# A change to a kernel

A Trainium2 kernel in raw Bass. Each change is traced through the code before it is run; then its result is given, and at the end why.

## The inputs

From the reference program:

~~~python
D_MODEL = 1024
BATCH = 1
SEQ = 512
DEPTH = 1
DEC_BATCH = 8
DEC_SEQ = 4
PAST_LEN = 4096
PAGE_SIZE = 128
S5_WIDTH = D_MODEL // 2
S5_GROUP = 16
S5_GROUPS = S5_WIDTH // S5_GROUP
S5_STATE = 64
MLA_HEADS = 8
QK_NOPE = 64
QK_ROPE = 32
V_DIM = 64
Q_LORA = 384
KV_LORA = 256
ROPE_BASE = 10000.0
Q_BLOCK = 128
D_FF = 2816
NORM_EPS = 1e-6
IN_WIDTH = S5_WIDTH + Q_LORA + KV_LORA + QK_ROPE + 2 * D_MODEL
SPLITS = (S5_WIDTH, S5_WIDTH + Q_LORA, S5_WIDTH + Q_LORA + KV_LORA,
          S5_WIDTH + Q_LORA + KV_LORA + QK_ROPE, S5_WIDTH + Q_LORA + KV_LORA + QK_ROPE + D_MODEL)
kernel_name = "hybrid_s5_mla_macaron_step"
~~~

The reference program's inputs, by name, type and shape:

~~~text
x_prompt: float32 [1, 512, 1024]
x_sample: float32 [8, 4, 1024]
cache_latent: float32 [1, 320, 128, 256]
cache_k_rope: float32 [1, 320, 128, 32]
state_ssm_re: float32 [1, 8, 32, 64]
state_ssm_im: float32 [1, 8, 32, 64]
page_table: int32 [8, 32]
g_ffn1: float32 [1, 1024]
w_ffn1_gate: float32 [1, 1024, 2816]
w_ffn1_up: float32 [1, 1024, 2816]
w_ffn1_down: float32 [1, 2816, 1024]
g_mix: float32 [1, 1024]
w_in: float32 [1, 1024, 3232]
s5_a_re: float32 [1, 32, 64]
s5_a_im: float32 [1, 32, 64]
s5_log_dt: float32 [1, 32]
s5_b_re: float32 [1, 32, 64, 16]
s5_b_im: float32 [1, 32, 64, 16]
s5_c_re: float32 [1, 32, 16, 64]
s5_c_im: float32 [1, 32, 16, 64]
s5_d: float32 [1, 32, 16]
w_glu: float32 [1, 512, 512]
b_glu: float32 [1, 512]
w_a_out: float32 [1, 512, 1024]
g_q: float32 [1, 384]
w_uq: float32 [1, 384, 8, 96]
g_kv: float32 [1, 256]
w_uk: float32 [1, 256, 8, 64]
w_uv: float32 [1, 256, 8, 64]
w_b_out: float32 [1, 512, 1024]
w_out: float32 [1, 1024, 1024]
g_ffn2: float32 [1, 1024]
w_ffn2_gate: float32 [1, 1024, 2816]
w_ffn2_up: float32 [1, 1024, 2816]
w_ffn2_down: float32 [1, 2816, 1024]
g_final: float32 [1024]
~~~

## The kernel

This version passes the check below. Parts that the changes do not touch are left out, as marked.

~~~python
import math
import numpy as np
import concourse.bass as bass
from concourse import mybir
FP = mybir.dt.float32
FR = mybir.dt.float32r
U32 = mybir.dt.uint32
I32 = mybir.dt.int32
ALU = mybir.AluOpType
ACT = mybir.ActivationFunctionType
AX = mybir.AxisListType
P = 128
D_MODEL, SEQ, DEC_BATCH, DEC_SEQ = 1024, 512, 8, 4
NEW = DEC_BATCH * DEC_SEQ
TOK = SEQ + NEW
HALF = TOK // 2
KC = D_MODEL // P
# ... lines 18 to 20 left out
UC = S5_WIDTH // P
ST = S5_GROUPS * S5_STATE // P
SEG = 128
NSEG = SEQ // SEG
H, NOPE, ROPE, VD = 8, 64, 32, 64
Q_LORA, KV_LORA = 384, 256
QC, LC = Q_LORA // P, KV_LORA // P
# ... lines 28 to 33 left out
UPB = N_PAGES // UNIT
# ... lines 35 to 43 left out
def build(nc, a):
# ... lines 45 to 81 left out
    s5p = new("s5p", [24, ST])
# ... lines 83 to 86 left out
    stat = new("stat", [5, DEC_BATCH * (UPB + 1)])
# ... lines 88 to 112 left out
    RX, RH, RT, RF = 2 * KC * T4, 2 * max(BLOCKS) * T4, 8 * T4, 229344 - rf
    q = inside("q", [H, TOK], FP, rx, 0, RX)
    u = inside("u", [UC, TOK], FP, rh, 0, RH)
    ckv = inside("ckv", [LC, TOK], FP, rh, 4 * T4, RH)
# ... lines 117 to 122 left out
    w_uv = inside("w_uv", [LC, H * VD], FP, rh, 16 * T4 + 12800, RH)
# ... lines 124 to 128 left out
    rq = inside("rq", [TOK], FP, rt, 6 * T4, RT)
# ... lines 130 to 144 left out
    o_t = inside("o_t", [UC, TOK], FP, rt, 4 * T4, RT)
# ... lines 146 to 163 left out
    z_hi = inside("z_hi", [UC, TOK], FR, s5_at, 4 * T4, S5_SIZE)
# ... lines 165 to 173 left out
    olat = inside("olat", [LC, H, NEW], FP, s5_at, 8 * T4 + 5120, S5_SIZE)
# ... lines 175 to 181 left out
    m_hi = inside("m_hi", [KC, TOK], FR, rh, 0, RH)
    m_lo = at("m_lo", [KC, TOK], FR, s5_at)
# ... lines 184 to 194 left out
    (ARE, AIM, LDT, DT, MAG, TH, NTURN, SINT, SHALF, COST, ABR, ABI, DEN, KRE, KIM, TA, TB, NR, C7, NS7, S7) = range(21)
    GU = [2 * n for n in BLOCKS]
    S_MIX = 2 * D_FF // P + 2 * KC
    S_Q = S_MIX + 10
    S_GLU = S_Q + H // 2
# ... lines 200 to 205 left out
    T_GLU = T_Q + H
    T_V = T_GLU + UC
    T_H = T_V + 4
    T_B = T_H + 3 * H
    T_OUT = T_B + 2 * KC
# ... lines 211 to 227 left out
    N_FFN1, N_MIX, N_KV, N_Q, N_FFN2, N_FIN = range(6)
# ... lines 229 to 255 left out
    S = type("Sems", (), sem)
# ... lines 257 to 259 left out
    def _(sp):
# ... lines 261 to 296 left out
        sp.wait_ge(S.tile_done, S_MIX)
# ... lines 298 to 313 left out
        sp.wait_ge(S.tile_done, T_Q)
        load(bw[:, :, :, :], a["b_w"], S.b_in)
        unit(0)
        sp.wait_ge(S.tile_done, T_GLU)
        load(newmask[0:HT, :], a["newmask"], S.mask_in)
        load(n_h0[:, :, :, :], a["h0"], S.h0_in)
        sp.wait_ge(S.evac, T_GLU)
        sp.wait_ge(S.q_done, H)
        for v in range(1, DEC_BATCH * UPB):
            unit(v)
            if v == 3:
                sp.wait_ge(S.kvn_done, LC)
# ... lines 326 to 329 left out
        sp.wait_ge(S.rot_done, ST)
# ... lines 331 to 345 left out
    def _(act):
# ... lines 347 to 351 left out
        def split_hi(s, tiles, i=0, n=None):
# ... lines 353 to 356 left out
            if tiles is not None:
                act.wait_ge(S.tile_done, tiles)
            nc.scalar.copy(w_hi[:, s % 2, 0:n, :], raw[:, s % NRAW, 0:n, :]).then_inc(S.hi_done, 1)
        def split_next(s):
            split_hi(s, last_tile(s - 2) + 1)
# ... lines 362 to 371 left out
        def ffn(s0, t0, f0, norm, g_next, norm_next):
            s, t, f = s0, t0, f0
            for b, nb in enumerate(BLOCKS):
                def gate_up(i, last=False):
                    for r in range(4):
# ... lines 377 to 381 left out
                        if r % 2 == 0:
                            act.wait_ge(S.evac, t + r + 1 + 4 * i)
                            nc.scalar.activation(silu[:, j, :], gate[:, j, :], ACT.Silu).then_inc(S.silu_done, 1)
                        else:
                            act.wait_ge(S.hid_done, f + j + 1 + 2 * i)
                            nc.scalar.copy(hid_hi[:, 2 * i + j, :], hid[:, j, :]).then_inc(S.hidh_done, 1)
# ... lines 388 to 391 left out
                gate_up(nb // 2 - 1, last=True)
# ... lines 393 to 395 left out
                for m in range(KC):
                    split_hi(s + m + 2, t + m + 1)
                    if b == 1:
                        act.wait_ge(S.evac, t + m + 1)
# ... lines 400 to 407 left out
        def s5_parameters():
            act.wait_ge(S.s5_in, 48)
            nc.scalar.activation(s5p[:, DT, :], s5p[:, LDT, :], ACT.Exp).then_inc(S.s5_act, 1)
            act.wait_ge(S.s5_dve, 1)
            nc.scalar.activation(s5p[:, MAG, :], s5p[:, TA, :], ACT.Exp).then_inc(S.s5_act, 1)
            act.wait_ge(S.s5_dve, 2)
            nc.scalar.activation(s5p[:, SINT, :], s5p[:, TH, :], ACT.Sin)
            nc.scalar.activation(s5p[:, SHALF, :], s5p[:, TH, :], ACT.Sin, scale=0.5).then_inc(S.s5_act, 1)
# ... lines 416 to 427 left out
        for i in range(10):
            split_hi(t + i + 2, t + i + 1)
            if i == 0:
                root(N_MIX, 0, D_MODEL)
            if i == 3:
                act.wait_ge(S.evac, t + 3)
                for k in range(LC):
# ... lines 435 to 448 stand in the diff
        act.wait_ge(S.new_nm, 1)
        nc.scalar.activation(p_new[0:HT, :], s_new[0:HT, :], ACT.Exp).then_inc(S.new_exp, 1)
        def unit_exp(v):
            c = column(v)
# ... lines 453 to 455 left out
            nc.scalar.activation(p_n[:, v % 2, :], e[:, v % 2, 0:UJ * PAGE], ACT.Exp, bias=stat[:, 0, c:c + 1],
                                 accum_out=stat[:, 1, c:c + 1]).then_inc(S.un_exp, 1)
            nc.scalar.activation(stat[:, 3, c:c + 1], stat[:, 2, c:c + 1], ACT.Exp)
        unit_exp(0)
        for v in range(DEC_BATCH * UPB):
            act.wait_ge(S.un_t, v + 1)
            if v >= 2:
                act.wait_ge(S.un_pv, v - 1)
# ... lines 464 to 481 stand in the diff
        for i in range(UC):
            for k in (2 * i, 2 * i + 1):
                nc.scalar.activation(xb_hi[:, k, :], h[:, k, :], ACT.Copy, scale=gains[:, G_MIX + k:G_MIX + k + 1]).then_inc(S.xhi_done, 1)
            if i % 2 == 1:
                split_next(S_GLU + i // 2 + 2)
            act.wait_ge(S.evac, T_GLU + i + 1)
# ... lines 488 to 490 left out
        glu_product(UC - 1)
        def turned(n):
# ... lines 493 to 496 left out
            nc.scalar.copy(pt_p[:, n % 2, 0:w], e[:, 2, 0:w]).then_inc(S.pt_done, 1)
        def gates(t, count):
            for x in range(2):
                act.wait_ge(S.evac, t + x + 1)
                nc.scalar.activation(gate_m[:, x, :], gate_m[:, x, :], ACT.Tanh, scale=0.5).then_inc(S.gate_done, 1)
        for n in range(4 * H):
# ... lines 503 to 507 left out
            nc.scalar.activation(p_p[:, n % 2, 0:w], e[:, n % 2, 0:w], ACT.Exp, bias=stat[:, 0, n:n + 1],
                                 accum_out=stat[:, 1, n:n + 1]).then_inc(S.exp_done, 1)
            if n >= 1:
                turned(n - 1)
            if hd % 2 == 0 and i == 2:
                split_next(S_A + 3 * hd // 2 + 2)
            if hd % 2 == 1 and i == 0:
                gates(branch_tile(hd - 1), hd)
                split_next(S_A + 3 * (hd // 2) + 3)
            if hd % 2 == 0 and hd > 0 and i == 0:
                split_next(S_A + 3 * hd // 2 + 1)
        turned(4 * H - 1)
        split_next(S_B + 1)
        act.wait_ge(S.o_done, H)
        for c in range(UC):
            nc.scalar.copy(o_hi[:, c, :], o_t[:, c, :]).then_inc(S.oh_done, 1)
        act.wait_ge(S.kept, 32)
        def merged_hi(m):
            act.wait_ge(S.merged_done, m + 1)
            nc.scalar.activation(m_hi[:, m, :], merged[:, m % 2, :], ACT.Copy, scale=0.5).then_inc(S.mh_done, 1)
        for i in range(KC // 2):
            s, t = S_B + 3 * i, T_B + 4 * i
            split_next(s + 2)
            gates(t, None)
            split_next(s + 3)
# ... lines 533 to 538 left out
        for m in range(KC):
            split_hi(S_OUT + m + 2, T_OUT + m + 1)
            act.wait_ge(S.evac, T_OUT + m + 1)
# ... lines 542 to 546 left out
    def _(pool):
# ... lines 548 to 559 left out
        def ffn(t0, f0, norm_next):
            t, f = t0, f0
            for b, nb in enumerate(BLOCKS):
                with pool.Fori(0, nb // 2) as i:
                    for j in range(2):
                        pool.wait_ge(S.silu_done, f + j + 1 + 2 * i)
                        pool.wait_ge(S.evac, t + 2 * j + 2 + 4 * i)
# ... lines 567 to 575 left out
        def phase_table():
# ... lines 577 to 610 left out
            nc.gpsimd.tensor_scalar(s5p[:, NS7, :], s5e[:, m, 1, :], -1.0, None, ALU.mult).then_inc(S.table_done, 1)
        add_squares(N_FFN1, KC)
        ffn(0, 0, N_MIX)
        pool.wait_ge(S.evac, S_MIX + 1)
        nc.gpsimd.tensor_tensor(ktrig[:, :], kraw[:, :], trig[:, :], ALU.mult).then_inc(S.ktrig_done, 1)
        add_squares(N_KV, LC)
        add_squares(N_Q, QC)
        for hd in range(H):
            pool.wait_ge(S.evac, T_Q + hd + 1)
# ... lines 620 to 626 left out
        def sum_out(j):
            pool.wait_ge(S.bwd_done, j + 1)
# ... lines 629 to 632 left out
            nc.gpsimd.tensor_copy(s5p[:, 22:24, j], s_h[:, j % 2, :, SEQ - 1]).then_inc(S.h_done, 1)
        def gather(v):
            if v >= DEC_BATCH * UPB:
                return
            if v >= NKR:
                pool.wait_ge(S.un_pe, v - NKR + 1)
            for j in range(UJ):
                n = v * UJ + j
                nc.gpsimd.indirect_dma_start(kr[v % NKR][:, j, :], None, a["kr_src"],
                                             bass.IndirectOffsetOnAxis(ap=gidx32[:, n:n + 1].bitcast(U32), axis=0)
                                             ).then_inc(sem["rope_in%d" % (v % NKR)], 16)
        def sample_step(t):
            ar, ai = (s5p[:, x, :].rearrange("p (j o) -> p j o", o=1).to_broadcast([P, ST, DEC_BATCH]) for x in (ABR, ABI))
            now = [n_h[:, :, x, t::DEC_SEQ] for x in range(2)]
            xin = [n_x[:, :, x, t::DEC_SEQ] for x in range(2)]
            kre, kim = (s5p[:, x, :].rearrange("p (j o) -> p j o", o=1).to_broadcast([P, ST, DEC_BATCH]) for x in (KRE, KIM))
# ... lines 649 to 657 left out
            nc.gpsimd.tensor_tensor(n_tmp[:, 2], old[1], ar, ALU.mult)
            link(nc.gpsimd.tensor_tensor(n_tmp[:, 3], old[0], ai, ALU.mult))
            nc.gpsimd.tensor_tensor(n_tmp[:, 0], n_tmp[:, 0], n_tmp[:, 1], ALU.subtract)
            link(nc.gpsimd.tensor_tensor(n_tmp[:, 2], n_tmp[:, 2], n_tmp[:, 3], ALU.add))
            nc.gpsimd.tensor_tensor(now[0], n_tmp[:, 0], xin[0], ALU.add)
# ... lines 663 to 672 stand in the diff
            gather(v)
        pool.wait_ge(S.h0_in, 16)
        for j in range(ST):
            if j == 3:
                pool.wait_ge(S.nx_done, 4)
            if j + 1 < ST:
                sum_in(j + 1)
            sum_out(j)
            gather(2 * j + NKR)
            gather(2 * j + NKR + 1)
# ... lines 683 to 687 left out
        pool.wait_ge(S.h_done, ST)
        for x, (k, hh) in zip((NTURN, TH, SHALF, DEN), ((KRE, 22), (KIM, 23), (KRE, 23), (KIM, 22))):
            ins = nc.gpsimd.tensor_tensor(s5p[:, x, :], s5p[:, k, :], s5p[:, hh, :], ALU.mult)
        link(ins)
        nc.gpsimd.tensor_tensor(s5p[:, 22, :], s5p[:, NTURN, :], s5p[:, TH, :], ALU.subtract)
        nc.gpsimd.tensor_tensor(s5p[:, 23, :], s5p[:, SHALF, :], s5p[:, DEN, :], ALU.add).then_inc(S.h_last, 1)
        pool.wait_ge(S.ny_pe, 1)
        pool.wait_ge(S.y_pe, ST)
        pool.wait_ge(S.h_last, 1)
        for x in range(2):
            ins = nc.gpsimd.tensor_copy(k_h[NOPE:NOPE + ROPE, x, :], krope[NOPE:NOPE + ROPE, 0:SEQ])
        ins.then_inc(S.krope_cp, 1)
        pool.wait_ge(S.krope_cp, 1)
        for m in range(KC):
            pool.wait_ge(S.evac, T_B + 4 * (m // 2) + 2 + m % 2 + 1)
            if m >= 2:
                pool.wait_ge(S.m_ready, m - 1)
# ... lines 705 to 712 left out
    def _(dve):
# ... lines 714 to 718 left out
        def split_lo(s, i=0, n=None):
            if s >= S_END:
                return
            n = slot_chunks(s) if n is None else n
            dve.wait_ge(S.hi_done, s + 1 + 4 * i)
            nc.vector.tensor_tensor(w_lo[:, s % 2, 0:n, :], raw[:, s % NRAW, 0:n, :],
                                    w_hi[:, s % 2, 0:n, :].bitcast(FP), ALU.subtract).then_inc(S.lo_done, 1)
        def scaled_lo(dst, src, g, hi, done, value, inc):
            dve.wait_ge(done, value)
            nc.vector.scalar_tensor_tensor(out=dst, in0=src, scalar=gains[:, g:g + 1], in1=hi.bitcast(FP),
                                           op0=ALU.mult, op1=ALU.subtract).then_inc(inc, 1)
        def inverse(norm, dst, link_it=True):
            dve.wait_ge(S.rms_done, norm + 1)
            ins = nc.vector.reciprocal(dst[:, :], rms[:, :])
            if link_it:
                link(ins)
        def scale_out(t, dst, by, lo=0, hi=P):
            dve.wait_ge(S.tile_done, t + 1)
            nc.vector.tensor_tensor(halves(dst), d[lo:hi, t % 2, :, 0:HALF], halves(by[lo:hi, :]), ALU.mult).then_inc(S.evac, 1)
        def ffn(s0, t0, f0, norm, g_next, x_count):
            s, t = s0, t0
            for b, nb in enumerate(BLOCKS):
                def gate_up(i, last=False):
                    for r in range(4):
# ... lines 743 to 746 left out
                        dve.wait_ge(S.tile_done, t + r + 1 + 4 * i)
                        nc.vector.tensor_tensor(halves(dst), d[:, r % 2, :, 0:HALF], halves(rstd[:, :]), ALU.mult).then_inc(S.evac, 1)
# ... lines 749 to 758 left out
                for m in range(KC):
                    split_lo(s + m + 2)
                    dve.wait_ge(S.tile_done, t + m + 1)
                    nc.vector.scalar_tensor_tensor(out=halves(h[:, m, :]), in0=dtile(t + m), scalar=0.5, in1=halves(h[:, m, :]),
                                                   op0=ALU.mult, op1=ALU.add).then_inc(S.evac, 1)
# ... lines 764 to 766 left out
        def s5_parameters():
            def p(x):
                return s5p[:, x, :]
# ... lines 770 to 773 left out
            link(nc.vector.tensor_tensor(p(TA), p(ARE), p(DT), ALU.mult))
# ... lines 775 to 791 left out
            tt(TA, AIM, AIM, ALU.mult)
            tt(DEN, DEN, TA, ALU.add)
            link(nc.vector.reciprocal(p(DEN), p(DEN)))
            link(nc.vector.tensor_scalar(p(NR), p(ABR), -1.0, None, ALU.add))
            tt(TA, NR, ARE, ALU.mult)
            tt(TB, ABI, AIM, ALU.mult)
            tt(TA, TA, TB, ALU.add)
            tt(KRE, TA, DEN, ALU.mult)
            tt(TA, ABI, ARE, ALU.mult)
            tt(TB, NR, AIM, ALU.mult)
            tt(TA, TA, TB, ALU.subtract)
            tt(KIM, TA, DEN, ALU.mult)
            nc.vector.engine_nop().then_inc(S.s5_dve, 1)
        dve.wait_ge(S.gains_in, 16)
        for k in range(KC):
# ... lines 807 to 809 left out
            if k < 2:
                split_lo(k)
        dve.wait_ge(S.consts_in, 112)
        ffn(0, 0, 0, N_FFN1, G_MIX, KC)
        t = S_MIX
        dests = [kraw, ckv[:, 0, :], ckv[:, 1, :], cq[:, 0, :], cq[:, 1, :], cq[:, 2, :]] + [u[:, c, :] for c in range(UC)]
        for i in range(10):
# ... lines 817 to 822 stand in the diff
                nc.vector.tensor_copy(halves(krope[:, :]), e[:, 0:2, 0:HALF]).then_inc(S.krope_done, 1)
            if i == 6:
                inverse(N_KV, rkv)
# ... lines 826 to 835 stand in the diff
            t = T_Q + hd
            if hd % 2 == 0:
                dve.wait_ge(S.tile_done, t + 1)
            dve.wait_ge(S.tile_done, t + 1)
            if hd >= 2:
                dve.wait_ge(S.q_done, hd - 1)
            nc.vector.tensor_tensor(halves(q[0:NOPE, hd, :]), d[0:NOPE, t % 2, :, 0:HALF], halves(rq[0:NOPE, :]), ALU.mult)
            nc.vector.tensor_tensor(halves(qparts[NOPE:NOPE + ROPE, hd % 2, 0, :]), d[NOPE:NOPE + ROPE, t % 2, :, 0:HALF],
                                    halves(trigq[NOPE:NOPE + ROPE, :]), ALU.mult)
            nc.vector.tensor_tensor(halves(qparts[NOPE:NOPE + ROPE, hd % 2, 1, :]), d[NOPE + ROPE:P, t % 2, :, 0:HALF],
                                    halves(trigq[NOPE + ROPE:P, :]), ALU.mult).then_inc(S.evac, 1)
            if hd % 2 == 1 and hd // 2 + 2 < H // 2:
                split_lo(S_Q + hd // 2 + 2)
# ... lines 849 to 864 left out
        for c in range(LC):
# ... lines 866 to 868 left out
        nc.vector.memset(stat[:, 0, 0::UPB + 1], -MASKED)
        nc.vector.memset(stat[:, 4, 0::UPB + 1], 0.0)
# ... lines 871 to 873 left out
        link(nc.vector.tensor_tensor(s_new[0:HT, :], e[0:HT, 3, 0:DEC_BATCH * NEW], newmask[0:HT, :], ALU.add))
        link(nc.vector.tensor_reduce(stat[0:HT, 0, 0::UPB + 1], by_batch, AX.X, ALU.max, negate=True))
        nm = stat[0:HT, 0, 0::UPB + 1].rearrange("p (b o) -> p b o", o=1).to_broadcast([HT, DEC_BATCH, NEW])
        nc.vector.tensor_tensor(by_batch, by_batch, nm, ALU.add).then_inc(S.new_nm, 1)
        nc.vector.tensor_copy(v_new[0:NEW, :], e[0:NEW, 3, 256:256 + KV_LORA]).then_inc(S.vnew_done, 1)
        dve.wait_ge(S.new_exp, 1)
        nc.vector.tensor_reduce(stat[0:HT, 4, 0::UPB + 1], p_new[0:HT, :].rearrange("p (b n) -> p b n", b=DEC_BATCH), AX.X, ALU.add)
        dve.wait_ge(S.new_t, 1)
        nc.vector.tensor_copy(pt_new[0:NEW, :], e[0:NEW, 2, 0:DEC_BATCH * HT]).then_inc(S.new_pt, 1)
# ... lines 883 to 885 left out
        def scan(j, segments):
            if segments[0] == 0:
                dve.wait_ge(S.in_done, j + 1)
                if j >= 1:
                    dve.wait_ge(S.bwd_done, j)
# ... lines 891 to 905 left out
        def backward(j):
            if j >= 1:
                dve.wait_ge(S.h_done, j)
# ... lines 909 to 913 left out
            nc.vector.tensor_tensor(seg(s_bwd[:, 3, :]), si, c, ALU.mult).then_inc(S.bwd_done, 1)
# ... lines 915 to 918 left out
        def unit_max(v):
# ... lines 920 to 922 left out
            link(nc.vector.tensor_reduce(stat[:, 2, one], e[:, v % 2, 0:UJ * PAGE], AX.X, ALU.max, negate=True))
            link(nc.vector.tensor_tensor(stat[:, 0, one], stat[:, 2, one], stat[:, 0, before], ALU.min))
            nc.vector.tensor_tensor(stat[:, 2, one], stat[:, 0, one], stat[:, 0, before], ALU.subtract).then_inc(S.un_nm, 1)
        def unit_add(v):
# ... lines 927 to 929 left out
            nc.vector.scalar_tensor_tensor(out=stat[:, 4, one], in0=stat[:, 4, before], scalar=stat[:, 3, one],
                                           in1=stat[:, 1, one], op0=ALU.mult, op1=ALU.add)
            nc.vector.scalar_tensor_tensor(out=o_n[:, b, :], in0=o_n[:, b, :], scalar=stat[:, 3, one],
                                           in1=e[:, 3, 0:KV_LORA], op0=ALU.mult, op1=ALU.add).then_inc(S.un_o, 1)
        def aside(v):
            if v < 4:
                dve.wait_ge(S.nx_pe, v + 1)
                nc.vector.tensor_copy(n_x[:, v::4, :, :], new_p.rearrange("p (c x n) -> p c x n", c=UC, x=2)).then_inc(S.nx_done, 1)
# ... lines 938 to 942 left out
        for v in range(DEC_BATCH * UPB):
# ... lines 944 to 946 left out
            elif j + 1 < ST:
# ... lines 948 to 958 left out
            if v == DEC_BATCH * UPB - 4:
                dve.wait_ge(S.ny_pe, 1)
                for c in range(UC):
                    ins = nc.vector.scalar_tensor_tensor(out=y[:, c, SEQ:TOK], in0=u[:, c, SEQ:TOK], scalar=gains[:, DSKIP + c:DSKIP + c + 1],
                                                         in1=y_n[:, c * NEW:(c + 1) * NEW], op0=ALU.mult, op1=ALU.add)
                ins.then_inc(S.ny_done, 1)
        last = slice(UPB, None, UPB + 1)
        nc.vector.tensor_scalar(s5p[:, NR, 0:8], stat[:, 0, last], -1.0, None, ALU.mult).then_inc(S.c_max, 1)
        dve.wait_ge(S.c_t, 1)
        link(nc.vector.tensor_reduce(comb[0:8, 0:HT], e[0:8, 0, 0:P].rearrange("p (g n) -> p n g", g=GRP), AX.X, ALU.max))
        nc.vector.tensor_copy(comb[0:8, 128:256].rearrange("p (g n) -> p g n", g=GRP),
                              comb[0:8, 0:HT].rearrange("p (o n) -> p o n", o=1).to_broadcast([8, GRP, HT])).then_inc(S.c_b, 1)
# ... lines 971 to 984 stand in the diff
        for b in range(DEC_BATCH):
            ins = nc.vector.tensor_scalar(o_n[:, b, :], o_n[:, b, :], s5p[:, NR, 8 + b:9 + b], None, ALU.mult)
        ins.then_inc(S.c_o, 1)
        def glu_product(i):
            dve.wait_ge(S.glu_act, i + 1)
            nc.vector.scalar_tensor_tensor(out=y[:, i, :], in0=gate_m[:, i % 2, :], scalar=1.0, in1=y[:, i, :],
                                           op0=ALU.add, op1=ALU.mult).then_inc(S.zg_done, 1)
            dve.wait_ge(S.gh_done, i + 1)
            nc.vector.scalar_tensor_tensor(out=g_lo[:, i, :], in0=y[:, i, :], scalar=0.5, in1=g_hi[:, i, :].bitcast(FP),
                                           op0=ALU.mult, op1=ALU.subtract).then_inc(S.g_ready, 1)
# ... lines 995 to 1000 stand in the diff
                split_lo(S_GLU + i // 2 + 2)
            dve.wait_ge(S.tile_done, T_GLU + i + 1)
            nc.vector.tensor_scalar(halves(gate_m[:, i % 2, :]), dtile(T_GLU + i), gains[:, BGLU + i:BGLU + i + 1], None,
                                    ALU.add).then_inc(S.evac, 1)
# ... lines 1005 to 1020 stand in the diff
            nc.vector.tensor_copy(k_h[0:NOPE, hd % 2, :], d[0:NOPE, t % 2, 0, :]).then_inc(S.evac, 1)
        def inverse_sum(n):
            dve.wait_ge(S.exp_done, n + 1)
            link(nc.vector.reciprocal(stat[:, 2, n:n + 1], stat[:, 1, n:n + 1]))
            if n >= 2:
                dve.wait_ge(S.t_pe, n - 1)
            nc.vector.tensor_scalar(diag[:, n % 2, :], ident[:, :], stat[:, 2, n:n + 1], None, ALU.mult).then_inc(S.diag_done, 1)
        def attended(hd):
            dve.wait_ge(S.o_pe, 4 * hd + 4)
            lo = VD * (hd % 2)
            nc.vector.tensor_copy(o_t[lo:lo + VD, hd // 2, 0:SEQ], e[lo:lo + VD, 3, :]).then_inc(S.o_done, 1)
        def branch(t, hd, x, dst):
            if hd % 2 == 0:
                scale_out(t + x, gate_m[:, x, :], rstd)
            else:
                dve.wait_ge(S.gate_done, hd + x)
                dve.wait_ge(S.tile_done, t + x + 1)
                nc.vector.scalar_tensor_tensor(out=halves(dst), in0=halves(gate_m[:, x, :]), scalar=1.0, in1=dtile(t + x),
                                               op0=ALU.add, op1=ALU.mult).then_inc(S.evac, 1)
        keys(0)
        for n in range(4 * H):
# ... lines 1042 to 1044 left out
            nc.vector.tensor_reduce(stat[:, 0, n:n + 1], e[:, n % 2, 0:w], AX.X, ALU.max, negate=True).then_inc(S.nm_done, 1)
# ... lines 1046 to 1053 left out
            if hd % 2 == 0 and i == 3:
                split_lo(S_A + 3 * hd // 2 + 2)
            if hd % 2 == 1 and i == 1:
                split_lo(S_A + 3 * (hd // 2) + 3)
            if hd % 2 == 0 and hd > 0 and i == 1:
                split_lo(S_A + 3 * hd // 2 + 1)
# ... lines 1060 to 1063 left out
        split_lo(S_B + 1)
        attended(H - 1)
        for c in range(UC):
            dve.wait_ge(S.oh_done, c + 1)
            nc.vector.tensor_tensor(o_lo[:, c, :], o_t[:, c, :], o_hi[:, c, :].bitcast(FP), ALU.subtract).then_inc(S.o_ready, 1)
        def merged_lo(m):
            dve.wait_ge(S.mh_done, m + 1)
            nc.vector.scalar_tensor_tensor(out=m_lo[:, m, :], in0=merged[:, m % 2, :], scalar=0.5, in1=m_hi[:, m, :].bitcast(FP),
                                           op0=ALU.mult, op1=ALU.subtract).then_inc(S.m_ready, 1)
# ... lines 1073 to 1086 left out
        for m in range(KC):
            t = T_OUT + m
            split_lo(S_OUT + m + 2)
            dve.wait_ge(S.tile_done, t + 1)
            nc.vector.tensor_tensor(halves(h[:, m, :]), dtile(t), halves(h[:, m, :]), ALU.add).then_inc(S.evac, 1)
# ... lines 1092 to 1099 left out
    def _(pe):
        mm = nc.tensor.matmul
        def products(par, pos, c0, nk, xh, xl, m=P, wait_x=None, value=0, columns=(0, 1)):
            for k in range(nk):
                if wait_x is not None:
                    pe.wait_ge(wait_x, value + k + 1)
                for w, x in ((w_hi, xh), (w_hi, xl), (w_lo, xh)):
                    for b in columns:
                        first = k == 0 and x is xh and w is w_hi
                        stop = k == nk - 1 and w is w_lo
                        ins = mm(d[0:m, par, b, 0:HALF], w[:, pos, c0 + k, 0:m], x[:, k, b * HALF:(b + 1) * HALF], start=first, stop=stop)
            return ins
        def tile(s, t, pos, c0, nk, xh, xl, i_s=0, i_t=0, free=True, **kw):
            pe.wait_ge(S.lo_done, s + 1 + i_s)
            if free:
                pe.wait_ge(S.evac, t - 1 + i_t)
            products(t % 2, pos, c0, nk, xh, xl, **kw).then_inc(S.tile_done, 1)
        def column_sums(norm, bank, before=None):
# ... lines 1118 to 1120 left out
            for b in range(2):
                ins = mm(e[:, bank + b, 0:HALF], ones[:, :], m_sum[:, b * HALF:(b + 1) * HALF], start=True, stop=True)
            ins.then_inc(S.ss_done, 1)
        def ffn(s0, t0, f0, norm, x_count, before):
            s, t, f = s0, t0, f0
            for b, nb in enumerate(BLOCKS):
                wx = dict(wait_x=S.x_ready, value=x_count) if b == 0 else {}
                tile(s, t, 0, 0, KC, x_hi, x_lo, free=t > 0, **wx)
# ... lines 1129 to 1135 left out
                tile(s, t, 0, 0, nb, hid_hi, hid_lo, wait_x=S.hidl_done, value=f - nb)
# ... lines 1137 to 1143 left out
        for i in range(10):
            wx = dict(wait_x=S.x_ready, value=KC) if i == 0 else {}
            tile(t + i, t + i, i % 2, 0, KC, x_hi, x_lo, **wx)
            if i == 0:
                column_sums(N_MIX, 0, (S.rms_done, N_FFN1 + 1))
            if i == 4:
                pe.wait_ge(S.ktrig_done, 1)
                pe.wait_ge(S.rms_done, N_MIX + 1)
                for b in range(2):
# ... lines 1153 to 1159 stand in the diff
                pe.wait_ge(S.fwd_done, j)
            lo, c = 32 * (j % 4), j // 4
            mm(x_s[:, x, :], bw[lo:lo + 32, x, c, :], u[lo:lo + 32, c, 0:SEQ], start=True, stop=True).then_inc(S.x_pe, 1)
        def latent_queries(hd):
            pe.wait_ge(S.evac, T_Q + hd + 1)
            for c in range(LC):
                mm(e[:, 0, c * 256 + hd * NEW:c * 256 + (hd + 1) * NEW], w_ukt[0:NOPE, hd, c * P:(c + 1) * P],
                   q[0:NOPE, hd, SEQ:TOK], start=True, stop=True)
        pe.wait_ge(S.mixw_in, 48)
        for hd in range(H):
            wx = dict(wait_x=S.cq_ready, value=0) if hd == 0 else {}
            tile(S_Q + hd // 2, T_Q + hd, (S_Q + hd // 2) % 2, 3 * (hd % 2), QC, cq_hi, cq_lo, **wx)
# ... lines 1172 to 1181 left out
        mm(e[:, 1, 0:256], ropesum[NOPE:NOPE + ROPE, :],
           q[NOPE:NOPE + ROPE, :, SEQ:TOK].rearrange("p h (b t) -> p b h t", b=DEC_BATCH), start=True, stop=True).then_inc(S.qlat_pe, 1)
        pe.wait_ge(S.qlat_done, 1)
        for b in range(DEC_BATCH):
            o = e[0:HT, 3, b * NEW:(b + 1) * NEW]
            for c in range(LC):
                mm(o, qlat[:, c, b, :], ckv[:, c, SEQ:TOK], start=c == 0, stop=False)
            ins = mm(o, qrep[0:ROPE, b, :], krope[0:ROPE, SEQ:TOK], start=False, stop=True)
        for c in range(LC):
            ins = mm(e[0:NEW, 3, 256 + c * P:256 + (c + 1) * P], ckv[:, c, SEQ:TOK], ident[:, :], start=True, stop=True)
        ins.then_inc(S.new_s, 1)
        def new_values(b, out):
            return mm(out, pt_new[0:NEW, b * HT:(b + 1) * HT], v_new[0:NEW, :], start=True, stop=True)
        def outputs(j):
# ... lines 1196 to 1198 left out
            pe.wait_ge(S.h_done, j + 1)
            mm(y_s[lo:lo + 32, :], kc[:, 0, j, :], s_h[:, j % 2, 0, :], start=True, stop=False)
            mm(y_s[lo:lo + 32, :], kc[:, 1, j, :], s_h[:, j % 2, 1, :], start=False, stop=True).then_inc(S.y_pe, 1)
        def unit_scores(v):
# ... lines 1203 to 1207 left out
            for c in range(LC):
                for g in range(GRP):
                    mm(e[32 * g:32 * g + 32, x, 0:UJ * PAGE], qlat[:, c, b, :], kv[v % NKV][:, g::GRP, c * PAGE:(c + 1) * PAGE],
# ... lines 1211 to 1222 left out
        def unit_values(v):
# ... lines 1224 to 1226 left out
            for j in range(UJ):
                for g in range(GRP):
                    ins = mm(e[32 * g:32 * g + 32, 3, 0:KV_LORA], pt_n[:, v % 2, j * P + 32 * g:j * P + 32 * g + 32],
                             kv[v % NKV][:, GRP * j + g, 2 * PAGE:2 * PAGE + KV_LORA], start=j == 0, stop=j == UJ - 1)
            ins.then_inc(S.un_pv, 1)
        def aside(v):
            if v < 4:
# ... lines 1234 to 1236 left out
                for c in range(UC):
                    for x in range(2):
                        o = (2 * c + x) * NEW
                        ins = mm(new_p[:, o:o + NEW], bw[rows, x, c, :], u[rows, c, SEQ:TOK], start=True, stop=True)
# ... lines 1241 to 1246 left out
        def keep_warm(out, columns):
            mm(out[:, 512 - columns:512], ident[:, :], trig[:, 0:columns], start=True, stop=True)
        def sample_outputs():
            pe.wait_ge(S.nh_done, 1)
            pe.wait_ge(S.new_done, DEC_BATCH)
            for j in range(ST):
                lo = 32 * (j % 4)
                o = y_n[lo:lo + 32, (j // 4) * NEW:(j // 4 + 1) * NEW]
                mm(o, cre[:, j, :], n_h[:, j, 0, :], start=True, stop=False)
                ins = mm(o, cim[:, j, :], n_h[:, j, 1, :], start=False, stop=True)
# ... lines 1257 to 1259 left out
        for b in range(DEC_BATCH):
            ins = mm(e[0:NEW, 2, b * HT:(b + 1) * HT], p_new[0:HT, b * NEW:(b + 1) * NEW], ident[0:HT, 0:HT], start=True, stop=True)
# ... lines 1262 to 1268 left out
        for v in range(DEC_BATCH * UPB):
            j = v // 2
            unit_turn(v)
            if v % 2 == 0 and j + 1 < ST:
                state_inputs(j + 1, 0)
# ... lines 1274 to 1280 stand in the diff
                state_inputs(j + 1, 1)
            if v % 2 == 1 and j >= 1:
                outputs(j - 1)
            if v:
                pe.wait_ge(S.un_o, v)
            keep_warm(e[:, 3, :], 256)
# ... lines 1287 to 1289 left out
        def glu(i):
            s = S_GLU + i // 2
            wx = dict(wait_x=S.z_ready, value=0) if i == 0 else {}
            tile(s, T_GLU + i, s % 2, 4 * (i % 2), UC, z_hi, z_lo, **wx)
        pe.wait_ge(S.c_max, 1)
        mm(e[0:8, 0, 0:P], s5p[:, NR, 0:8], ident[:, :], start=True, stop=True).then_inc(S.c_t, 1)
# ... lines 1296 to 1304 stand in the diff
            for b in range(DEC_BATCH):
                o = c * 256 + b * HT
                ins = mm(e[:, 0, o:o + HT], o_n[:, b, c * P:(c + 1) * P], groupsum[:, 0:HT], start=True, stop=True)
# ... lines 1308 to 1318 stand in the diff
            for c in range(LC):
# ... lines 1320 to 1325 stand in the diff
            for c in range(LC):
                ins = mm(d[0:NOPE, t % 2, 0, :], w_uk[:, c, hd * NOPE:(hd + 1) * NOPE], ckv[:, c, 0:SEQ],
                         start=c == 0, stop=c == LC - 1)
            ins.then_inc(S.tile_done, 1)
        def scores(n):
            hd, i = n // 4, n % 4
            if i == 0:
                pe.wait_ge(S.evac, key_tile(hd) + 1)
            if n >= 2:
                pe.wait_ge(S.exp_done, n - 1)
            mm(e[:, n % 2, 0:(i + 1) * P], q[0:NOPE + ROPE, hd, i * P:(i + 1) * P], k_h[0:NOPE + ROPE, hd % 2, 0:(i + 1) * P],
               start=True, stop=False)
            mm(e[:, n % 2, i * P:(i + 1) * P], ident[:, :], causal[:, :], start=False, stop=True).then_inc(S.s_pe, 1)
        def turn(n):
# ... lines 1340 to 1342 left out
            for k in range(n % 4 + 1):
                ins = mm(e[:, 2, k * P:(k + 1) * P], p_p[:, n % 2, k * P:(k + 1) * P], diag[:, n % 2, :], start=True, stop=True)
            ins.then_inc(S.t_pe, 1)
        def values(n):
# ... lines 1347 to 1351 left out
            for k in range(i + 1):
                ins = mm(e[lo:lo + VD, 3, i * P:(i + 1) * P], v_p[:, k, hd * VD:(hd + 1) * VD], pt_p[:, n % 2, k * P:(k + 1) * P],
                         start=k == 0, stop=k == i)
            ins.then_inc(S.o_pe, 1)
        def branch(hd, i):
# ... lines 1357 to 1359 left out
            if hd == 1 and i == 0:
                pe.wait_ge(S.g_ready, UC)
            if b == 0:
                pe.wait_ge(S.lo_done, s + 1)
                pe.wait_ge(S.evac, t - 1)
            if hd % 2 == 0:
                ins = products(t % 2, s % 2, 0, KC, xb_hi, xb_lo, columns=(b,))
            else:
                ins = products(t % 2, s % 2, UC * x, UC, g_hi, g_lo, columns=(b,))
            if b == 1:
                ins.then_inc(S.tile_done, 1)
        pe.wait_ge(S.krope_cp, 1)
        keys(0)
        pe.wait_ge(S.c_ot, 1)
# ... lines 1374 to 1388 left out
        for i in range(KC // 2):
            s, t = S_B + 3 * i, T_B + 4 * i
            if i:
                tile(s, t, s % 2, 0, KC, xb_hi, xb_lo)
            tile(s + 1, t + 1, (s + 1) % 2, 0, KC, xb_hi, xb_lo)
            if i == 0:
# ... lines 1395 to 1404 stand in the diff
def chunks(w):
    k, m = w.shape
    return w.reshape(k // 128, 128, m // 128, 128).transpose(2, 1, 0, 3).reshape(m // 128, 128, k)
def columns(v):
    return v.reshape(-1, 128).T
def laid_out(i):
# ... lines 1411 to 1414 left out
    x = np.concatenate([i["x_prompt"].reshape(SEQ, D_MODEL), i["x_sample"].reshape(NEW, D_MODEL)])
# ... lines 1416 to 1433 left out
    glu = pair(chunks(one["w_glu"]))
# ... lines 1435 to 1437 left out
    out["w_post"] = np.concatenate([glu, branch(w_in[:, g0:g0 + D_MODEL], one["w_a_out"]),
                                    branch(w_in[:, g0 + D_MODEL:], one["w_b_out"]), chunks(one["w_out"])])
    out["w_ukt"] = one["w_uk"].transpose(2, 1, 0)
    out["w_uk"] = one["w_uk"].reshape(LC, P, H * NOPE).transpose(1, 0, 2)
    out["w_uv"] = one["w_uv"].reshape(LC, P, H * VD).transpose(1, 0, 2)
# ... lines 1443 to 1445 left out
    states = lambda v: v.reshape(-1, ST, P)
    dt = np.broadcast_to(one["s5_log_dt"][:, None], (S5_GROUPS, S5_STATE))
    out["s5par"] = np.concatenate([states(v) for v in (one["s5_a_re"], one["s5_a_im"], dt)]).transpose(2, 0, 1)
    def block_diagonal(v):
        o = np.zeros((2, S5_STATE, ST, 2, S5_GROUP), f32)
        for g in range(2):
            o[g, :, :, g, :] = v[g::2].transpose(1, 0, 2)
        return o.reshape(P, ST, 2 * S5_GROUP)
# ... lines 1454 to 1483 left out
def kernel(**inputs):
# ... lines 1485 to 1494 left out
    y, ckv, kr = tokens(r["y_out"]), tokens(r["ckv_out"]), r["krope_out"].T
# ... lines 1496 to 1502 left out
~~~

## The check

Each version is built for the chip and then run in the instruction-level simulator with its race detector on. The run must end, and the outputs must be finite and agree with the reference within bounds. A version can fail by a data race, a semaphore race, a deadlock, NaN or inf, wrong values, a read of memory that it has not written, or a refusal by the build. The simulator fills memory that was never written with NaN and refuses most reads of bytes that still belong to an earlier tile.

## Change 1, to the kernel above

~~~diff
--- before.py
+++ after.py
@@ -435,14 +435,15 @@
                     square(N_KV, k, ckv[:, k, :])
             if i == 5:
                 root(N_KV, 2, KV_LORA)
-            if i == 7:
+            if i == 6:
                 act.wait_ge(S.evac, t + 6)
                 act.wait_ge(S.sum_done, SUM0[N_KV] + 1)
                 for k in range(QC):
                     square(N_Q, k, cq[:, k, :])
                     nc.scalar.activation(cq_hi[:, k, :], cq[:, k, :], ACT.Copy,
                                          scale=gains[:, G_Q + k:G_Q + k + 1]).then_inc(S.cqh_done, 1)
-            if i == 9:
+            if i == 8:
+                act.wait_ge(S.kvn_done, LC)
                 root(N_Q, 2, Q_LORA)
         for p in range(H // 2 - 2):
             split_hi(S_Q + p + 2, T_Q + 2 * p + 2)
@@ -464,18 +465,20 @@
             nc.scalar.copy(pt_n[:, v % 2, :], e[:, 2, 0:UJ * P]).then_inc(S.un_pt, 1)
             if v + 1 < DEC_BATCH * UPB:
                 unit_exp(v + 1)
-        act.wait_ge(S.c_max, 2)
-        nc.scalar.activation(s5p[:, TA, 0:8], s5p[:, TB, 0:8], ACT.Exp).then_inc(S.c_f, 1)
         act.wait_ge(S.ny_done, 1)
-        act.wait_ge(S.bwd_done, ST)
         for c in range(UC):
             act.wait_ge(S.skip_done, c + 1)
             nc.scalar.activation(y[:, c, :], y[:, c, :], ACT.Gelu_apprx_tanh).then_inc(S.gelu_done, 1)
-            act.wait_ge(S.gelu_done, c + 1)
-            nc.scalar.copy(z_hi[:, c, :], y[:, c, :]).then_inc(S.zh_done, 1)
-            if c >= 2:
-                act.wait_ge(S.h_done, ST)
-                split_next(S_GLU + c - 2)
+            for k in range(3) if c == 2 else (range(3, 4) if c == 3 else ()):
+                if k == 0:
+                    act.wait_ge(S.bwd_done, ST)
+                act.wait_ge(S.gelu_done, k + 1)
+                nc.scalar.copy(z_hi[:, k, :], y[:, k, :]).then_inc(S.zh_done, 1)
+                if k % 2 == 1:
+                    act.wait_ge(S.h_done, ST)
+                    split_next(S_GLU + k // 2)
+        act.wait_ge(S.c_max, 2)
+        nc.scalar.activation(s5p[:, TA, 0:8], s5p[:, TB, 0:8], ACT.Exp).then_inc(S.c_f, 1)
         def glu_product(i):
             act.wait_ge(S.zg_done, i + 1)
             nc.scalar.activation(g_hi[:, i, :], y[:, i, :], ACT.Copy, scale=0.5).then_inc(S.gh_done, 1)
@@ -663,10 +666,10 @@
             link(nc.gpsimd.tensor_tensor(now[1], n_tmp[:, 2], xin[1], ALU.add))
         pool.wait_ge(S.idx_done, 1)
         pool.wait_ge(S.tile_done, T_GLU)
+        gather(0)
         nc.gpsimd.memset(o_n[:, :, :], 0.0).then_inc(S.o_clear, 1)
+        gather(1)
         sum_in(0)
-        gather(0)
-        gather(1)
         gather(2)
         pool.wait_ge(S.new_pt, 1)
         for v in range(OWN_KR, NKR):
@@ -817,6 +820,8 @@
             split_lo(t + i + 2)
             if i == 0:
                 inverse(N_MIX, rstd)
+            if i == 9:
+                inverse(N_Q, rq)
             scale_out(t + i, dests[i][:, :], rstd)
             if i == 5:
                 dve.wait_ge(S.krot_done, 1)
@@ -826,10 +831,9 @@
                 for c in range(LC):
                     nc.vector.scalar_tensor_tensor(out=ckv[:, c, :], in0=ckv[:, c, :], scalar=gains[:, G_KV + c:G_KV + c + 1],
                                                    in1=rkv[:, :], op0=ALU.mult, op1=ALU.mult).then_inc(S.kvn_done, 1)
-            if i == 8:
+            if i == 7:
                 for c in range(QC):
                     scaled_lo(cq_lo[:, c, :], cq[:, c, :], G_Q + c, cq_hi[:, c, :], S.cqh_done, c + 1, S.cq_ready)
-        inverse(N_Q, rq)
         link(nc.vector.tensor_scalar(rq[:, :], rq[:, :], SCALE, None, ALU.mult))
         link(nc.vector.tensor_tensor(trigq[:, :], trig[:, :], rq[:, :], ALU.mult))
         for hd in range(H):
@@ -971,14 +975,14 @@
         dve.wait_ge(S.c_lt, 1)
         nc.vector.tensor_tensor(s5p[:, TB, 0:8], s5p[:, NR, 0:8], e[:, 1, 0:8], ALU.subtract).then_inc(S.c_max, 1)
         add_skip(UC - 1)
-        dve.wait_ge(S.c_f, 1)
-        nc.vector.tensor_tensor(s5p[:, TB, 8:16], s5p[:, TA, 0:8], stat[:, 4, last], ALU.mult).then_inc(S.c_w, 1)
         dve.wait_ge(S.nls, 16)
         for c in range(UC):
             dve.wait_ge(S.zh_done, c + 1)
             nc.vector.tensor_tensor(z_lo[:, c, :], y[:, c, :], z_hi[:, c, :].bitcast(FP), ALU.subtract).then_inc(S.z_ready, 1)
-            if c >= 2:
-                split_lo(S_GLU + c - 2)
+            if c % 2 == 1:
+                split_lo(S_GLU + c // 2)
+        dve.wait_ge(S.c_f, 1)
+        nc.vector.tensor_tensor(s5p[:, TB, 8:16], s5p[:, TA, 0:8], stat[:, 4, last], ALU.mult).then_inc(S.c_w, 1)
         dve.wait_ge(S.c_u, 1)
         link(nc.vector.reciprocal(s5p[:, TA, 8:16], e[:, 2, 0:8]))
         link(nc.vector.tensor_tensor(s5p[:, NR, 8:16], s5p[:, TA, 8:16], s5p[:, TA, 0:8], ALU.mult))
@@ -995,6 +999,10 @@
         for i in range(UC):
             if i == 2:
                 dve.wait_ge(S.c_olat, 1)
+                for c in range(LC):
+                    ins = nc.vector.tensor_copy(olat[:, c].rearrange("p h (b t) -> p b h t", b=DEC_BATCH),
+                                                e[:, 0, c * 256:(c + 1) * 256].rearrange("p (b h t) -> p b h t", b=DEC_BATCH, h=H))
+                ins.then_inc(S.c_olat_sb, 1)
             for k in (2 * i, 2 * i + 1):
                 scaled_lo(xb_lo[:, k, :], h[:, k, :], G_MIX + k, xb_hi[:, k, :], S.xhi_done, 2 * KC + k + 1, S.x_ready)
             if i % 2 == 1:
@@ -1005,16 +1013,11 @@
             if i >= 1:
                 glu_product(i - 1)
         glu_product(UC - 1)
-        dve.wait_ge(S.c_olat, 1)
-        for c in range(LC):
-            ins = nc.vector.tensor_copy(olat[:, c].rearrange("p h (b t) -> p b h t", b=DEC_BATCH),
-                                        e[:, 0, c * 256:(c + 1) * 256].rearrange("p (b h t) -> p b h t", b=DEC_BATCH, h=H))
-        ins.then_inc(S.c_olat_sb, 1)
+        dve.wait_ge(S.c_uv, 1)
+        nc.vector.tensor_copy(o_t[:, :, SEQ:TOK], e[:, 1, 0:UC * NEW].rearrange("p (c n) -> p c n", c=UC)).then_inc(S.c_ot, 1)
         for k in range(4):
             dve.wait_ge(S.tile_done, T_V + k + 1)
             nc.vector.tensor_copy(v_p[:, k, :], d[:, (T_V + k) % 2, 0, :]).then_inc(S.evac, 1)
-        dve.wait_ge(S.c_uv, 1)
-        nc.vector.tensor_copy(o_t[:, :, SEQ:TOK], e[:, 1, 0:UC * NEW].rearrange("p (c n) -> p c n", c=UC)).then_inc(S.c_ot, 1)
         def keys(hd):
             t = key_tile(hd)
             dve.wait_ge(S.tile_done, t + 1)
@@ -1153,7 +1156,7 @@
                     ins = mm(e[:, b, 0:HALF], ropesum[0:2 * ROPE, :], ktrig[0:2 * ROPE, b * HALF:(b + 1) * HALF], start=True, stop=True)
                 ins.then_inc(S.krot_done, 1)
                 column_sums(N_KV, 2)
-            if i == 8:
+            if i == 7:
                 column_sums(N_Q, 2, (S.rms_done, N_KV + 1))
         def state_inputs(j, x):
             if j >= 1:
@@ -1274,7 +1277,7 @@
             aside(v)
             if v:
                 pe.wait_ge(S.un_pt, v)
-            keep_warm(e[:, (v + 1) % 2, :], 512)
+            keep_warm(e[:, (v + 1) % 2, :], 384)
             if v + 1 < DEC_BATCH * UPB:
                 unit_scores(v + 1)
             if v % 2 == 0 and j + 1 < ST:
@@ -1296,9 +1299,9 @@
         pe.wait_ge(S.c_b, 1)
         mm(e[:, 1, 0:8], comb[0:8, 128:256], ident[0:8, 0:8], start=True, stop=True).then_inc(S.c_lt, 1)
         outputs(ST - 1)
+        glu(0)
         pe.wait_ge(S.c_w, 1)
         mm(e[:, 2, 0:8], groupsum[:, :], s5p[:, TB, 8:16], start=True, stop=True).then_inc(S.c_u, 1)
-        glu(0)
         glu(1)
         pe.wait_ge(S.c_o, 1)
         for c in range(LC):
@@ -1308,11 +1311,6 @@
         ins.then_inc(S.c_olat, 1)
         glu(2)
         glu(3)
-        for k in range(4):
-            pe.wait_ge(S.evac, T_V + k - 1)
-            for c in range(LC):
-                ins = mm(d[:, (T_V + k) % 2, 0, :], ckv[:, c, k * P:(k + 1) * P], w_uv[:, c, :], start=c == 0, stop=c == LC - 1)
-            ins.then_inc(S.tile_done, 1)
         pe.wait_ge(S.c_olat_sb, 1)
         for hd in range(H):
             lo = VD * (hd % 2)
@@ -1320,6 +1318,11 @@
                 ins = mm(e[lo:lo + VD, 1, (hd // 2) * NEW:(hd // 2 + 1) * NEW], w_uv[:, c, hd * VD:(hd + 1) * VD], olat[:, c, hd, :],
                          start=c == 0, stop=c == LC - 1)
         ins.then_inc(S.c_uv, 1)
+        for k in range(4):
+            pe.wait_ge(S.evac, T_V + k - 1)
+            for c in range(LC):
+                ins = mm(d[:, (T_V + k) % 2, 0, :], ckv[:, c, k * P:(k + 1) * P], w_uv[:, c, :], start=c == 0, stop=c == LC - 1)
+            ins.then_inc(S.tile_done, 1)
         def keys(hd):
             t = key_tile(hd)
             pe.wait_ge(S.evac, t - 1)
@@ -1395,10 +1398,10 @@
                 pe.wait_ge(S.o_ready, UC)
             tile(s + 2, t + 2, s % 2, 0, UC, o_hi, o_lo)
             tile(s + 2, t + 3, s % 2, UC, UC, o_hi, o_lo)
-        pe.wait_ge(S.m_ready, KC)
         for m in range(KC):
             s = S_OUT + m
-            tile(s, T_OUT + m, s % 2, 0, KC, m_hi, m_lo)
+            wx = dict(wait_x=S.m_ready, value=0) if m == 0 else {}
+            tile(s, T_OUT + m, s % 2, 0, KC, m_hi, m_lo, **wx)
         ffn(S_FFN2, T_FFN2, D_FF // P, N_FFN2, 3 * KC, (S.o_done, H))
         column_sums(N_FIN, 0, (S.rms_done, N_FFN2 + 1))
     block.__exit__(None, None, None)
~~~

### Trace

1. Hunks in order.
- ACT mix loop: the N_Q squares and `cq_hi` move from i=7 to 6. `root(N_Q, 2, Q_LORA)` moves from i=9 to 8, behind a new `kvn_done` wait.
- ACT tail: the `c_max`/`c_f` Exp moves behind the Gelu loop. The `z_hi` copies are grouped at c=2 and c=3, with `split_next(S_GLU + k // 2)`.
- Pool: `gather(0)`, the `o_n` memset, `gather(1)`, then `sum_in(0)`.
- DVE: `inverse(N_Q, rq)` enters the loop at i=9, and `cq_lo` moves from i=8 to 7.
- DVE: the `c_f`/`c_w` product follows the `z_lo` loop, and `split_lo` comes at c=1 and 3.
- DVE: the `olat` copy moves to glu i=2, and the `o_t` sample copy goes ahead of `v_p`.
- PE: `column_sums(N_Q)` comes at i=7, and `keep_warm` uses 384 columns. `glu(0)` precedes `c_w`, the `c_uv` matmuls precede V, and the first output tile waits `m_ready` per chunk.

2. N_Q squares at ACT i=6. `dests` puts cq at indices 3, 4 and 5, so `act.wait_ge(S.evac, t + 6)` covers exactly tiles t..t+5. `split_hi(t+8, t+7)` precedes it. DVE evacuates tile t+5 without any cq_hi, so nothing circular arises. Can Pool's N_Q sum overwrite `m_sum` under the N_KV matmul? ACT ran `root(N_KV)` at i=5, which consumes those column sums in banks 2 and 3, so the N_KV matmuls are complete before any N_Q square is issued.

3. PE i=7. `column_sums(N_Q, 2, (S.rms_done, N_KV + 1))` waits for the earlier root before overwriting banks 2 and 3. The Pool sums it needs come from ACT i=6, whose tile wait is t+7. PE has issued t+7 before the sums, so that wait is met.

4. ACT i=8. Does `root(N_Q)` overwrite `rms` while DVE still reads it for `rkv`? `split_hi(t+10, t+9)` only implies evac t+7, which DVE posts at i=6 before `inverse(N_KV, rkv)`. That alone would be too weak. The new `act.wait_ge(S.kvn_done, LC)` needs value 2. It is posted by the two ckv products that follow the inverse, and this closes the question.

5. DVE i=7 and i=9. `scaled_lo` waits `cqh_done` 1, 2, 3, posted by ACT i=6. At i=9, `split_lo(t+11)` needs ACT's i=9 split, which needs tile_done t+10. PE tile t+9 needs evac t+8, from DVE i=7, and lo_done t+10, from `split_lo(t+9)` at i=7. The inverse then needs `rms_done` N_Q+1 from ACT i=8. All of these precede DVE's position, so there is no cycle. `rq` is linked inside `inverse`, and its later in-place scaling follows that. Apart from `o_t`, the other occupants of `rt` at 6*T4 and of the cq_hi/cq_lo bytes lie in omitted lines.

6. Pool. `gather(0)` still follows `idx_done` and tile_done T_GLU, and no `un_pe` wait applies for v < NKR. `kr` and `o_n` are live together afterwards, so their order is free. `sum_in(0)` only starts later, and neither gather waits on it.

7. ACT tail, by hand.
- c=0: skip_done 1, Gelu, gelu_done 1.
- c=1: the same for 2.
- c=2: Gelu 3, then k=0 waits bwd_done ST and gelu_done 1 and copies. k=1 waits gelu_done 2, copies, waits h_done ST and splits S_GLU. k=2 waits gelu_done 3.
- c=3: Gelu 4, k=3 waits gelu_done 4, copies, and splits S_GLU+1.
Every y chunk is complete before its copy, and four zh_done increments are made.

8. DVE side. z_lo 0 and 1, `split_lo(S_GLU)`, z_lo 2 and 3, `split_lo(S_GLU+1)` match ACT's order. The second Exp waits `c_max` 2, posted before `add_skip(UC - 1)`. DVE then waits `c_f` only after all z work, and ACT reaches it after all its splits. PE had to pass `outputs(ST - 1)` for skip_done 4, and that stands before `glu(0)`. `glu(0)` waits z_ready 1..4 and lo_done S_GLU+1, neither depending on `c_w`. No deadlock follows.

9. ACT's early `c_max` wait also ordered the last unit's work before Gelu and the splits. What remains? ACT has finished its own pt_n copy for the last v, but PE `unit_values` of the last unit may still read `pt_n` and kv. The writes now ahead of it are y, `z_hi` and `w_hi`. `y` keeps skip_done and ny_done, `z_hi` keeps bwd_done ST, and `w_hi` keeps h_done ST and its tile wait. Whether `z_hi` or `w_hi` shares bytes with `pt_n` or a kv slot stands in omitted allocation lines. No printed line shows an overlap, so this stays a residual risk.

10. Does `glu(0)` write d while state or output PSUM there is unread? Its first matmul waits z_ready 1, which DVE posts after `add_skip(UC - 1)` has consumed y_s, and `y_n` was consumed by ny_done. The c_u matmul writes bank 2, apart from d. `s5p` TB 8:16 is written once, with c_w, before it is read.

11. `olat` at glu i=2. PE issues glu(0), c_u, glu(1), c_olat, glu(2). glu(1) needs evac T_GLU, from DVE i=0, and c_o came from DVE earlier, so the i=2 wait ends. Is live `z_hi` hit? It spans 4*T4..8*T4 of the s5 area, while `olat` starts at 8*T4+5120, beyond it. Any other tensor there is unseen. Bank 0 is read after c_olat and not rewritten until scores, which PE issues after `c_ot`.

12. c_uv before V. PE waits `c_olat_sb`, writes bank 1 columns 0..127 in two partition halves, and posts c_uv. DVE waits c_uv, copies `o_t`, then takes V tiles. PE's first V tile needs evac T_V-1, from the glu evacuations already made. DVE's last read of bank 1's old contents, `e[:, 1, 0:8]`, is far earlier. `o_t` overlaps `rq`, whose last reads are in the q phase. `w_uv` was used by both blocks, and neither printed block has a load wait between them.

13. `keep_warm` with 384 writes columns 128..511 from `trig[:, 0:384]`, and trig has 544 columns. It touches the same bank at the same position, fewer bytes, with start set. The PSUM page says a start clears bits for the whole bank, so the next scores see the same clear. Part of the start flag of `unit_scores` is omitted.

14. Output tile. `wait_x=S.m_ready, value=0` makes chunk k wait k+1. `merged_lo` posts in m order after reading m_hi, so both operands of chunk k exist. Tiles m≥1 follow on the same PE queue after m_ready 8. d parity is guarded by evac T_OUT-1, meaning tile T_OUT-2 is out. The lo_done wait was already required and does not depend on this tile.

15. Weighing: no certain fault was found. The riskiest new access is ACT's `rms` overwrite at i=8, closed by `act.wait_ge(S.kvn_done, LC)`. The leftover doubt is a data race through unseen aliases of w_hi, z_hi, olat or the cq splits. The forecast is that the version should pass.

Verdict before the run: it passes the check (chance of passing: 77 in 100).

### Result

The version passed the check.

## Why change 1 passed

A near version failed with a data race:

~~~text
RaceCondition: Single-core race (core 0)
WRITE(m_rms_95) without proper synchronization with prior op READ(m_rms_95) which is DVE instruction #187, but this WRITE is only synchronized with DVE instructions through #186.
Prior Instruction I-5110 : DVE Reciprocal wait:S[rms_done]>=3 out=[dt.float32@rkv_97_set:[[544, 128], [1, 544]]] in=[dt.float32@m_rms_95_set:[[544, 128], [1, 544]]]  update:S[dve_own]++1
[cut]
~~~

From that version to this one:

~~~diff
--- before.py
+++ after.py
@@ -444,4 +444,5 @@
                                          scale=gains[:, G_Q + k:G_Q + k + 1]).then_inc(S.cqh_done, 1)
             if i == 8:
+                act.wait_ge(S.kvn_done, LC)
                 root(N_Q, 2, Q_LORA)
         for p in range(H // 2 - 2):
~~~

The easiest place to break is the single `rms` buffer. DVE reads it in `inverse(N_KV, rkv)` at mix step i=6, and `root(N_Q, 2, Q_LORA)`, moved from i=9 to i=8 on ACT, writes it again.

At i=8, ACT's tile wait is t+9. Tile t+8 needed only evac t+7, which DVE posts in step i=6 by `scale_out`, before the reciprocal. PE's `(S.rms_done, N_KV + 1)` orders the earlier root, not DVE's read of it. At i=9 the tile wait was t+10, so evac t+8 was needed. DVE posts that at i=7, after the inverse, which protected the passing kernel.

The new `act.wait_ge(S.kvn_done, LC)` needs 2, posted by the `ckv` products that use `rkv` after the linked inverse.

The near version lacks only that line. Its message names the read as I-5110, the reciprocal from `m_rms_95` into `rkv_97` with `rms_done>=3` (N_KV+1), DVE #187, while the write is synchronized only through #186. The writer is cut; it is likely `root(N_Q)`, and #186 is likely that `scale_out`.

The rule comes from the message and code: a rewrite must be ordered after the last read, and a semaphore posted before that read does not do it. What either version does on a chip is not run.

The trace in hindsight. The forecast was right, and step 4 decided it: it derived evac t+7 as too weak and closed the question with `kvn_done`, which the near run confirms.

Step 11 is false in "glu(1) needs evac T_GLU, from DVE i=0": count T_GLU is reached before the glu loop; i=0 posts T_GLU+1.

Step 12 is false in "from the glu evacuations already made": T_V-1 is T_GLU+3, posted at i=2 after `c_olat_sb`, so only PE's own wait ensures it.

Step 10's "written once" is likely false: `tt(TB, ...)` in `s5_parameters` also writes that row, though `tt` is left out.

Step 13 is inexact in "the next scores see the same clear": by the PSUM page a start matmul also sets the bits of the columns that it writes, so 512 columns leave all of them set and 384 leave columns 0..127 clear. This matters only if the scores lack a start flag.

Steps 5, 9 and 11 left aliases in omitted lines open, and step 13 a start flag. The pass settles these for the simulator only.

To carry over. When the rewrite of a shared scratch buffer moves one loop step earlier, recount which semaphore value the writer has really waited for and whether it is posted before or after the last read. Here one step turned evac t+8 into t+7, and only `kvn_done` covered the reciprocal.
